# A change to a kernel

A Trainium2 kernel in raw Bass. Each change is traced through the code before it is run; then its result is given, and at the end why.

## The inputs

From the reference program:

~~~python
D_MODEL = 1024
BATCH = 1
SEQ = 256
DEPTH = 1
HEAD_DIM = 64
W_BR = D_MODEL // 2
N_BRANCH = 3
H_A = W_BR // HEAD_DIM
MOBA_BLOCK = 256
MOBA_TOPK = 3
MOBA_QCHUNK = 32
DIL_PAIRS = ((128, 1), (512, 4), (2048, 16))
N_DIL = len(DIL_PAIRS)
H_B = W_BR // HEAD_DIM
DIL_QCHUNK = 64
H_C = W_BR // HEAD_DIM
KV_C = 2
SWA_WINDOW = 128
N_BUCKETS = 32
REL_MAX_DIST = 2048
H_TOT = H_A + N_DIL * H_B + H_C
OFF_A = 0
OFF_B = H_A
OFF_C = H_A + N_DIL * H_B
EPS = 1e-6
NEG_INF = -1e30
SPLIT_SIZES = ([W_BR] * 4
               + [N_DIL * W_BR] * 3 + [W_BR]
               + [W_BR, KV_C * HEAD_DIM, KV_C * HEAD_DIM, W_BR]
               + [N_BRANCH * D_MODEL])
C_IN = int(sum(SPLIT_SIZES))
SPLIT_POINTS = [int(v) for v in np.cumsum(SPLIT_SIZES)[:-1]]
D_MIX = D_MODEL
ATTN_HEADS = (D_MIX // 2) // HEAD_DIM
ATTN_DIM = ATTN_HEADS * HEAD_DIM
CONV_DIM = D_MIX - ATTN_DIM
CONV_K = 3
IDX_HEADS = 8
IDX_DIM = 64
IDX_SCALE = (IDX_DIM ** -0.5) * (IDX_HEADS ** -0.5)
def setup_inputs(seed=0):
    out = dict(first_inputs(seed))
    for name, value in second_inputs(seed + 1).items():
        if name != "x":
            out[name + "_2"] = value
    return out
def setup_inputs(seed=0):
    import zlib
    import numpy as np
    out = dict(_drawn_inputs(seed))
    spreads = {}
    factors = {'ln_g': 3.984,
     'qk_g': 5.259,
     'sinks': 56.136,
     'norm1_g_2': 8.825,
     'q_norm_g_2': 64.0,
     'k_norm_g_2': 64.0,
     'kidx_norm_g_2': 48.888,
     'norm2_g_2': 8.0,
     'w_router_2': 3.931,
     'router_bias_2': 8.0,
     'w1_2': 3.971,
     'w3_2': 3.718,
     'w2_2': 3.7,
     'ws1_2': 3.541,
     'ws3_2': 3.36,
     'ws2_2': 3.353}
    for name, (base, spread) in spreads.items():
        noise = np.random.default_rng([zlib.crc32(name.encode()), seed]).standard_normal(out[name].shape)
        drawn = base * np.exp(spread * noise) if base else spread * noise
        out[name] = __import__('jax').numpy.asarray(drawn.astype(out[name].dtype))
    for name, factor in factors.items():
        out[name] = (out[name] * factor).astype(out[name].dtype)
    return out
~~~

## The kernel

This version passes the check below. Parts that the changes do not touch are left out, as marked.

~~~python
import math
import numpy as np
import concourse.bass as bass
# ... lines 4 to 9 stand in the diff
AX = mybir.AxisListType
P = 128
TOK = 256
NT = TOK // P
DM = 1024
KT = DM // P
HD = 64
W_BR = 512
WK = W_BR // P
# ... lines 19 to 21 left out
N_EXP = 64
ED = 256
FT = ED // P
TOP_KEYS = 64
SCALE = HD ** -0.5
IDX_SCALE = (64 ** -0.5) * (8 ** -0.5)
ROUTED = 2.5
NREL = 383
# ... lines 30 to 36 stand in the diff
    + [("k", 3584 + 512 * g, 512, 4 + 4 * g) for g in range(3)]
    + [("v", 5120 + 512 * g, 512, 512 + 512 * g) for g in range(3)]
    + [("silu", 6656, 512, 1)]
    + [("q", 7168, 512, 16), ("kv", 7680, 256, 16), ("silu", 7936, 512, 2)]
# ... lines 41 to 139 left out
RING = 3
# ... lines 141 to 152 left out
    JOBS.append(_key)
BANKED = [it for it in SCHEDULE if it[0] in ("proj", "branch", "out1", "proj2", "out2")]
USE = {it: n for n, it in enumerate(BANKED)}
HEADS = [it[1] for it in SCHEDULE if it[0] == "score"]
# ... lines 157 to 163 stand in the diff
        TURNS.append(_it)
    if _it[0] == "turn_branch":
        TURNS += [_it + (t,) for t in range(NT)]
    if _it[0] in ("turn_merged", "norm", "start"):
# ... lines 168 to 172 left out
TURN = {it: n for n, it in enumerate(TURNS)}
NORMED = [it for it in BANKED if (it[0] == "proj" and CHUNKS[it[1]][0] in ("q", "k", "kv"))
          or (it[0] == "proj2" and CHUNKS2[it[1]][0] in ("q2", "k2", "kiwi"))]
NTH_NORM = {it: n for n, it in enumerate(NORMED)}
GATED = [it for it in BANKED if it[0] == "proj" and CHUNKS[it[1]][0] in ("silu", "gate")]
NTH_GATE = {it: n for n, it in enumerate(GATED)}
# ... lines 179 to 185 stand in the diff
        def sb(name, shape, dt=F32, stack=ctx):
            return stack.enter_context(nc.sbuf_tensor(name, shape, dt))
        sems = {}
        def S(name):
            if name not in sems:
                sems[name] = ctx.enter_context(nc.semaphore(name))
# ... lines 192 to 198 stand in the diff
        ones = sb("ones", [P, P])
        x = sb("x", [P, NT, DM])
        xT = sb("xT", [P, KT, TOK])
        ln_g = sb("ln_g_cols", [P, 3, KT])
        qk_g = sb("qk_g_cols", [P, 6])
        q_scale = sb("q_scale", [P, 3])
        g2 = sb("g2", [P, 3, HD])
# ... lines 206 to 208 left out
        gate_bc = sb("gate_bc", [P, 2, DM])
        mod = sb("mod_cols", [P, 4, KT])
        ada_acc = sb("ada_acc", [P, 2, CH])
        sq = sb("squares", [P, CH])
# ... lines 213 to 215 left out
        L = sb("logits", [P, 2, 3, 386])
        PT = sb("probsT", [P, 2, 3, 384])
# ... lines 218 to 223 left out
        qn = sb("qn", [P, 2, CH])
        first = ExitStack()
        tabT = sb("tabT", [32, 40], F32, first)
        bias = sb("bias", [P, BIAS_SLOTS, 256], F32, first)
        qT = sb("qT", [P, N_QP, TOK], F32, first)
        kT = sb("kT", [P, N_KP, TOK], F32, first)
        V = sb("V", [P, NT, V_COLS], F32, first)
        O = sb("O", [P, 3, NT, W_BR], F32, first)
        OT = sb("OT", [P, WK, TOK], F32, first)
        G = sb("G", [P, NT, 3 * DM], F32, first)
        egate = sb("egate", [P, CH], F32, first)
# ... lines 235 to 284 stand in the diff
            if kind == "k8":
                return slot.rearrange("p (k n) -> p k n", k=KT)
            if kind == "k4":
                return slot.rearrange("p (k n) -> p k n", k=WK)
# ... lines 289 to 292 left out
            if kind == "up":
                return slot.rearrange("p (m k n) -> p m k n", m=2, k=KT)
            return slot[:, 0:FT * DM].rearrange("p (f n) -> p f n", f=FT)
# ... lines 296 to 299 left out
        def _(sp):
            d_rows = "(p k) n -> p k n"
            def load(j):
                kind, arg = JOBS[j][0], JOBS[j][1:]
                done = S(f"ring_loaded_{j % RING}")
                if j >= RING:
                    last = LAST_STEP[j - RING]
                    if last[0] == "ada":
                        sp.wait_ge(S("ada_summed"), last[1] + 1)
                    else:
                        sp.wait_ge(S("bank_full"), USE[last] + 1)
                if kind == "w_in":
                    _, c0, w, _ = CHUNKS[arg[0]]
                    src = a["w_in"][0].rearrange(d_rows, k=KT)[:, :, c0:c0 + w]
                    sp.dma_start(view(j, "kv" if w == 256 else "k8"), src).then_inc(done, 16)
                elif kind == "w_in_2":
                    _, c0, w, _ = CHUNKS2[arg[0]]
                    src = a["w_in_2"][0].rearrange(d_rows, k=KT)[:, :, c0:c0 + w]
                    sp.dma_start(view(j, "kiwi" if w == 72 else "k8"), src).then_inc(done, 16)
                elif kind == "w_ada":
                    src = a["w_ada_2"][0].rearrange(d_rows, k=KT)[:, :, CH * arg[0]:CH * arg[0] + CH]
                    sp.dma_start(view(j, "k8"), src).then_inc(done, 16)
                elif kind == "w_branch":
                    src = a["w_branch"][0, arg[0]].rearrange("(k p) n -> p k n", p=P)
                    sp.dma_start(view(j, "k4"), src).then_inc(done, 16)
                elif kind == "w_out":
                    src = a["w_out"][0].rearrange("(k p) n -> p k n", p=P)[:, :, CH * arg[0]:CH * arg[0] + CH]
                    sp.dma_start(view(j, "k8"), src).then_inc(done, 16)
                elif kind == "w_out_2":
                    src = a["w_out_2"][0].rearrange("(k p) n -> p k n", p=P)[:, :, CH * arg[0]:CH * arg[0] + CH]
                    sp.dma_start(view(j, "k8"), src).then_inc(done, 16)
                elif kind == "shared_up":
                    for m, name in enumerate(("ws1_2", "ws3_2")):
                        sp.dma_start(view(j, "up")[:, m], a[name][0].rearrange(d_rows, k=KT)).then_inc(done, 16)
                else:
                    sp.dma_start(view(j, "down"), a["ws2_2"][0].rearrange("(p f) n -> p f n", f=FT))\
                      .then_inc(done, 16)
            at = 0
            for it in SCHEDULE:
                if it[0] == "start":
                    for t in range(NT):
                        sp.dma_start(x[:, t, :], a["x"][0, t * P:(t + 1) * P, :]).then_inc(S(f"x_loaded_{t}"), 16)
                if it[0] == "score" and it[1] < 24:
                    for g, (_, _, _, _, row) in enumerate(units_of(it[1])):
                        u = UNIT[it[1], g]
                        if u == 0:
                            sp.wait_ge(S("rel_ready"), 1)
                            sp.dma_start(rel_dram, relrow).then_inc(S("rel_stored"), 16)
                            sp.wait_ge(S("rel_stored"), 16)
                        if u >= BIAS_SLOTS:
                            sp.wait_ge(S("logits"), u - BIAS_SLOTS + 1)
                        src = bass.AP(rel_dram.tensor, row * NREL_PAD, [[1, P], [1, 2 * P]])
                        sp.dma_start(bias[:, u % BIAS_SLOTS, :], src).then_inc(S(f"bias_loaded_{u % BIAS_SLOTS}"), 16)
                if it[0] in WEIGHTS_OF and (WEIGHTS_OF[it[0]], it[1]) == JOBS[at]:
                    load(at)
# ... lines 355 to 383 stand in the diff
                sp.dma_start(out[0, t * P:(t + 1) * P, :], x[:, t, :]).then_inc(S("out_stored"), 16)
            sp.wait_ge(S("out_stored"), 16 * NT)
        @block.gpsimd
        def _(gp):
            gp.memset(half_neg[:, :], -0.5).then_inc(S("half_neg_set"), 1)
            gp.memset(ones[:, :], 1.0).then_inc(S("ones_set"), 1)
            small = S("small_loaded")
            gp.dma_start(consts[:, :], a["c_square"]).then_inc(S("consts_loaded"), 16)
# ... lines 392 to 394 left out
            for i, name in enumerate(("ln_g", "norm1_g_2", "norm2_g_2")):
# ... lines 396 to 398 left out
            for h in range(2):
                gp.dma_start(qk_g[HD * h:HD * h + HD, :], a["qk_g"][0].rearrange("g d -> d g")).then_inc(small, 16)
            gp.dma_start(sinks[:, :], a["sinks"].to_broadcast([P, 8])).then_inc(small, 16)
            for i, name in enumerate(("q_norm_g_2", "k_norm_g_2", "kidx_norm_g_2")):
                gp.dma_start(g2[:, i, :], a[name].to_broadcast([P, HD])).then_inc(small, 16)
            for i, s in enumerate((2, 5)):
                gp.dma_start(gate_bc[:, i, :], a["b_ada_2"][0:1, s * DM:(s + 1) * DM].to_broadcast([P, DM])).then_inc(small, 16)
            gp.wait_ge(S("half_neg_set"), 1)
            def inverse_root(width, count, ready, nth, done):
                gp.wait_ge(S(ready), nth)
# ... lines 409 to 412 left out
                gp.tensor_tensor(rstd[:, 0:width], msum[:, 0:width], half_neg[:, 0:width], ALU.pow)\
                  .then_inc(S(done), 1)
            inverse_root.n = 0
            nx = 0
            for it in SCHEDULE:
# ... lines 418 to 424 left out
                if it[0] == "out1" and it[1:] == (1, 1):
                    gp.wait_ge(S("bank_free"), USE[it] + 1)
                    late = S("late_loaded")
                    gp.dma_start(pos_i[:, :], a["positions_2"][0].rearrange("(t p) -> p t", p=P)).then_inc(late, 16)
                    for j in range(3):
                        gp.dma_start(conv_w[:, j, :], a["conv_w_2"][0, j].rearrange("(k p) -> p k", p=P)).then_inc(late, 16)
                    gp.dma_start(w_router[:, :, :], a["w_router_2"][0].rearrange("(p k) n -> p k n", k=KT)).then_inc(late, 16)
                    gp.dma_start(rbias[:, :], a["router_bias_2"].to_broadcast([P, N_EXP])).then_inc(late, 16)
        @block.scalar
        def _(act):
# ... lines 435 to 441 left out
            for it in SCHEDULE:
# ... lines 443 to 471 left out
                if it[0] == "turn":
# ... lines 473 to 476 left out
                    src = turn_b[:, :].rearrange("p (b n) -> p b n", b=4)
                    if kind == "q":
                        br = 0 if dst < 4 else (1 if dst < 16 else 2)
                        act.wait_ge(S("q_scale_ready"), 2)
                        act.activation(qT[:, dst:dst + 4, t * P:(t + 1) * P], src, ACT.Copy,
                                       scale=q_scale[:, br:br + 1]).then_inc(S("turn_free"), 1)
# ... lines 483 to 505 left out
                if it[0] == "turn2":
                    for g in range(4):
                        for t in range(NT):
                            act.wait_ge(S("turned"), TURN[it + (g, t)] + 1)
                            nb = 4 if g < 3 else 1
                            act.activation(T2[:, 4 * g:4 * g + nb, t * P:(t + 1) * P],
                                           turn_b[:, 0:P * nb].rearrange("p (b n) -> p b n", b=nb), ACT.Copy,
                                           scale=SCALE if g == 0 else 1.0).then_inc(S("turn_free"), 1)
                if it[0] == "rope":
                    act.wait_ge(S("angles_ready"), 1)
                    act.activation(trig[:, :, :, :], ang[:, :, :, :], ACT.Sin).then_inc(S("trig_ready"), 1)
                if it[0] == "index":
# ... lines 518 to 522 left out
                    act.activation(relu[:, h % 2, :], score_b[h % 2][:, 0:384], ACT.Relu).then_inc(S("relu_done"), 1)
# ... lines 524 to 534 left out
                if it[0] == "flip":
# ... lines 536 to 538 left out
                    for g in range(ng):
                        u = UNIT[n, g]
                        act.wait_ge(S("flipped"), u + 1)
                        if i >= 2:
                            act.wait_ge(S("value_product"), 2 * (i - 1))
                        act.activation(PT[:, i % 2, g, :], flip_b[u % 2][:, 0:384], ACT.Copy).then_inc(S("probsT"), 1)
# ... lines 545 to 562 stand in the diff
            def x_scale(t):
                nonlocal n_scaled
                dve.wait_ge(S("x_rstd"), n_scaled + 1)
                dve.tensor_scalar(xn, x[:, t, :], rstd[:, 0:1], None, ALU.mult).then_inc(S("x_scaled"), 1)
                n_scaled += 1
            def bc(ap2, n):
                return ap2.unsqueeze(2).to_broadcast([ap2.shape[0], ap2.shape[1], n])
            n_gt = 0
            n_idx = 0
            for it in SCHEDULE:
                kind0 = it[0]
                if kind0 in ("start", "norm"):
# ... lines 575 to 582 left out
                    for t in range(NT):
                        x_scale(t)
                        for q in range(2):
                            dve.wait_ge(S("turned"), TURN[it + (t, q)] + 1)
                            src = turn_b[:, :].rearrange("p (b n) -> p b n", b=4)
                            if kind0 == "start":
                                dve.tensor_tensor(xT[:, 4 * q:4 * q + 4, t * P:(t + 1) * P], src,
                                                  bc(ln_g[:, 0, 4 * q:4 * q + 4], P), ALU.mult).then_inc(S("turn_free"), 1)
# ... lines 591 to 598 left out
                if kind0 == "start":
                    dve.wait_ge(S("c_exp"), 1)
                    dve.tensor_scalar(c_col[:, 1, :], c_col[:, 1, :], 1.0, None, ALU.add).then_inc(S("c_step"), 1)
# ... lines 602 to 819 left out
                    def chain(ins):
                        nonlocal k
                        ins.then_inc(step, 1)
                        k += 1
                        dve.wait_ge(step, k)
# ... lines 825 to 857 left out
                if kind0 == "index":
# ... lines 859 to 861 left out
                    for t, (lo, w) in enumerate(((0, P), (P, 2 * P))):
                        o = score[:, lo:lo + w]
                        r = relu[:, h % 2, lo:lo + w]
                        done = S("index_half" if t == 0 else "index_added")
# ... lines 866 to 871 left out
                if kind0 == "topk":
                    step = S("topk_step")
                    k = 0
                    def chain(ins):
                        nonlocal k
                        ins.then_inc(step, 1)
                        k += 1
                        dve.wait_ge(step, k)
# ... lines 880 to 894 left out
                if kind0 == "router":
                    step = S("router_step")
                    k = 0
                    def chain(ins):
                        nonlocal k
                        ins.then_inc(step, 1)
                        k += 1
                        dve.wait_ge(step, k)
# ... lines 903 to 906 left out
                    dve.scalar_tensor_tensor(out=rarg[:, 1], in0=rarg[:, 0], scalar=2.0, in1=z, op0=ALU.mult,
                                             op1=ALU.subtract)\
                       .then_inc(S("router_args"), 1)
                    dve.wait_ge(S("router_exp"), 1)
                    chain(dve.tensor_scalar(rexp[:, 1], rexp[:, 1], 1.0, None, ALU.add))
                    chain(dve.reciprocal(rexp[:, 1], rexp[:, 1]))
                    chain(dve.tensor_tensor(sig[:, :, :], rexp[:, 0], rexp[:, 1], ALU.mult))
                    chain(dve.tensor_tensor(sel[:, :, :], sig[:, :, :],
                                            rbias[:, :].unsqueeze(1).to_broadcast([P, NT, N_EXP]), ALU.add))
                    for t in range(NT):
                        chain(dve.max(top8[:, t, :], sel[:, t, :]))
                        chain(dve.match_replace(out=sel[:, t, :], in_to_replace=top8[:, t, :], in_values=sel[:, t, :],
                                                imm_value=TAKEN))
                    chain(dve.tensor_scalar(sel[:, :, :], sel[:, :, :], TAKEN / 2, None, ALU.is_lt))
# ... lines 921 to 959 stand in the diff
                    tmp = qn[:, hf, :]
                    o = x[:, t, hf * CH:hf * CH + CH]
                    dve.tensor_tensor(tmp, acc_b[2 * t + hf][:, :], gate_bc[:, 1, hf * CH:hf * CH + CH], ALU.mult)\
                       .then_inc(S("final_step"), 1)
                    dve.wait_ge(S("final_step"), 2 * t + hf + 1)
                    dve.tensor_tensor(o, o, tmp, ALU.add).then_inc(S("out_ready"), 1)
        @block.tensor
        def _(pe):
# ... lines 968 to 974 left out
            for it in SCHEDULE:
# ... lines 976 to 979 left out
                if kind0 in ("start", "norm"):
                    base = {("start",): 0, ("norm", 0): NT, ("norm", 1): 2 * NT}[it]
                    for t in range(NT):
                        pe.wait_ge(S("x_scaled"), base + t + 1)
                        for q in range(2):
                            turn_bank(TURN[it + (t, q)])
                            for b in range(4):
                                k = 4 * q + b
                                mm = pe.transpose(turn_b[:, b * P:(b + 1) * P], xn[:, k:DM:KT], ident)
                            mm.then_inc(S("turned"), 1)
# ... lines 990 to 993 left out
                if kind0 == "proj":
# ... lines 995 to 1004 left out
                    for k in range(KT):
                        mm = pe.matmul(ps[:, 0:w], xT[:, k, t * P:(t + 1) * P], wv[:, k, :], start=(k == 0), stop=(k == KT - 1))
                    mm.then_inc(S("bank_full"), 1)
                if kind0 == "proj2":
# ... lines 1009 to 1018 left out
                    if kind in ("xc", "cg", "bg"):
                        for q in range(2):
                            ct = 2 * t + q
                            for k in range(KT):
                                mm = pe.matmul(ps[:, q * TOK:(q + 1) * TOK], wv[:, k, ct * P:(ct + 1) * P], xT[:, k, :],
                                               start=(k == 0), stop=(k == KT - 1))
                    else:
                        for k in range(KT):
                            mm = pe.matmul(ps[:, 0:w], xT[:, k, t * P:(t + 1) * P], wv[:, k, :], start=(k == 0), stop=(k == KT - 1))
                    mm.then_inc(S("bank_full"), 1)
                if kind0 in ("branch", "out1", "out2"):
                    n = USE[it]
                    ps = use_bank(n)
                    if kind0 == "branch":
                        _, i, hf, t = it
# ... lines 1034 to 1135 left out
                if kind0 == "flip":
                    n = it[1]
                    i = HEADS.index(n)
                    for g in range(len(units_of(n)) if n < 24 else 1):
# ... lines 1140 to 1143 left out
                        for b, lo in enumerate((0, P + 1, 2 * P + 1)):
                            mm = pe.transpose(flip_b[u % 2][:, b * P:(b + 1) * P], L[:, i % 2, g, lo:lo + P], ident)
                        mm.then_inc(S("flipped"), 1)
                if kind0 == "value":
# ... lines 1148 to 1160 left out
                    for t in range(NT):
                        o = value_b[:, 128 * (i % 2) + 64 * t:128 * (i % 2) + 64 * t + 64]
                        parts = [(g, kb) for g in range(ng) for kb in range(t + 1)]
                        for z, (g, kb) in enumerate(parts):
# ... lines 1165 to 1167 left out
                            mm = pe.matmul(o, PT[:, i % 2, g, lo:lo + P], v, start=(z == 0), stop=(z == len(parts) - 1))
                        mm.then_inc(S("value_product"), 1)
                if kind0 == "router":
                    pe.wait_ge(S("turn_free"), TURN["norm", 1, 1, 1] + 1)
                    pe.wait_ge(S("late_loaded"), 16 * N_LATE)
                    for t in range(NT):
                        for k in range(KT):
                            mm = pe.matmul(turn_b[:, N_EXP * t:N_EXP * t + N_EXP], xT[:, k, t * P:(t + 1) * P], w_router[:, k, :],
                                           start=(k == 0), stop=(k == KT - 1))
                    mm.then_inc(S("router_product"), 1)
            def up(w1, w3, f):
                for m, w in enumerate((w1, w3)):
                    for k in range(KT):
                        mm = pe.matmul(up_b[f][:, m * TOK:(m + 1) * TOK], w[:, k, f:ED:FT], xT[:, k, :],
                                       start=(k == 0), stop=(k == KT - 1))
                mm.then_inc(S(f"up_{f}"), 1)
            def down(w2, f, first_of_all):
                for t in range(NT):
                    for hf in range(2):
                        mm = pe.matmul(acc_b[2 * t + hf][:, :], hT[:, f, t * P:(t + 1) * P], w2[:, f, hf * CH:hf * CH + CH],
                                       start=first_of_all, stop=False, skip_group_check=True)
                return mm
            j = JOB["shared_up",]
            job_ready(pe, j)
            pe.wait_ge(S("probsT"), len(UNITS))
            wv = view(j, "up")
            for f in range(FT):
# ... lines 1195 to 1236 stand in the diff
    large = np.minimum(16 + (ratio * np.float32(16)).astype(np.int32), 31)
    return np.where(dist < 16, dist, large)
def shape_constants():
    sq = np.zeros((P, C_N), np.float32)
    p = np.arange(P)[:, None]
# ... lines 1242 to 1250 stand in the diff
    for row in range(40):
        ok = dist >= 0
        if 8 <= row < 32:
# ... lines 1254 to 1257 left out
        mask[row] = np.where(ok, 0.0, NEG)
    return {"c_square": sq, "c_hot": hot, "c_mask": mask}
# ... lines 1260 to 1269 left out
    for name, value in given.items():
# ... lines 1271 to 1277 left out
~~~

## The check

Each version is built for the chip and then run in the instruction-level simulator with its race detector on. The run must end, and the outputs must be finite and agree with the reference within bounds. A version can fail by a data race, a semaphore race, a deadlock, NaN or inf, wrong values, a read of memory that it has not written, or a refusal by the build. The simulator fills memory that was never written with NaN and refuses most reads of bytes that still belong to an earlier tile.

## Change 1, to the kernel above

~~~diff
--- before.py
+++ after.py
@@ -4,6 +4,7 @@
 from concourse import mybir
 from contextlib import ExitStack
 F32 = mybir.dt.float32
+F32R = mybir.dt.float32r
 I32 = mybir.dt.int32
 ALU = mybir.AluOpType
 ACT = mybir.ActivationFunctionType
@@ -30,7 +31,9 @@
 NREL_PAD = 384
 CH = 512
 N_ADA = 6 * DM // CH
-C_ID, C_CAUS, C_FREQ, C_TRI, C_IOTA, C_COL, C_N = 0, 128, 384, 392, 456, 520, 521
+C_ID, C_CAUS, C_FREQ, C_TRI, C_IOTA, C_THR_ROW = 0, 128, 384, 392, 520, 648
+C_COL, C_EXP, C_THR, C_N = 776, 777, 778, 779
+FAR = 1000.0
 CHUNKS = (
     [("q", 0, 512, 0), ("k", 512, 512, 0), ("v", 1024, 512, 0), ("silu", 1536, 512, 0)]
     + [("q", 2048 + 512 * g, 512, 4 + 4 * g) for g in range(3)]
@@ -157,7 +160,7 @@
 UNITS = [(n, g) for n in HEADS for g in range(len(units_of(n)) if n < 24 else 1)]
 UNIT = {ng: u for u, ng in enumerate(UNITS)}
 N_BIAS = sum(n < 24 for n, _ in UNITS)
-BIAS_SLOTS = 6
+BIAS_SLOTS = 5
 TURNS = []
 for _it in SCHEDULE:
     if _it[0] == "turn":
@@ -179,7 +182,8 @@
 ESLOTS = 3
 N_SMALL = 16
 N_LATE = 6
-ELOADS = 4
+NV = 2 * N_EXP
+MAX_WORK = N_EXP + TOK * 8 // (P + 1)
 def build(nc, a, out):
     ctx = ExitStack()
     with ctx:
@@ -192,7 +196,8 @@
             return sems[name]
         ctx.enter_context(nc.allow_non_contiguous_dma(reason="small vectors onto partitions"))
         rel_dram = nc.dram_tensor("rel_rows", (40, NREL_PAD), F32, kind="Internal").ap()
-        gate_dram = nc.dram_tensor("expert_gates", (N_EXP, TOK), F32, kind="Internal").ap()
+        place_rows = nc.dram_tensor("place_rows", (NV, TOK), F32, kind="Internal").ap()
+        place_cols = nc.dram_tensor("place_cols", (P, NV, 2 * NT), F32, kind="Internal").ap()
         ring = sb("ring", [P, RING, 4096])
         consts = sb("consts", [P, C_N])
         ident = consts[:, C_ID:C_ID + P]
@@ -235,50 +240,66 @@
         sinks = sb("sinks", [P, 8], F32, first)
         first.close()
         second = ExitStack()
-        pos_i = sb("pos_i", [P, NT], I32, second)
-        pos = sb("pos", [P, NT], F32, second)
-        ang = sb("ang", [P, NT, 2, 8], F32, second)
-        turns_f = sb("turns_f", [P, NT, 2, 8], F32, second)
-        turns_i = sb("turns_i", [P, NT, 2, 8], I32, second)
-        wrap = sb("wrap", [P, NT, 2, 8], F32, second)
-        trig = sb("trig", [P, NT, 2, 8], F32, second)
-        R = sb("rows2", [P, NT, 26, HD], F32, second)
-        rt = sb("rope_tmp", [P, 4, 25, 8], F32, second)
-        wi = sb("wi", [P, NT, 8], F32, second)
-        V2 = sb("V2", [P, NT, CH], F32, second)
-        T2 = sb("T2", [P, 13, TOK], F32, second)
-        relu = sb("relu", [P, 2, 384], F32, second)
-        score = sb("score", [P, 384], F32, second)
-        top8 = sb("top8", [P, 2, 8], F32, second)
-        selmask = sb("selmask", [P, 384], F32, second)
-        xcT = sb("xcT", [P, WK, TOK], F32, second)
-        uT = sb("uT", [P, WK, TOK + 2], F32, second)
-        cv = sb("cv", [P, TOK], F32, second)
-        conv_w = sb("conv_w_cols", [P, 3, WK], F32, second)
-        O2 = sb("O2", [P, NT, W_BR], F32, second)
-        mixT = sb("mixT", [P, KT, TOK], F32, second)
         w_router = sb("w_router", [P, KT, N_EXP], F32, second)
         rbias = sb("router_bias", [P, N_EXP], F32, second)
-        sig = sb("sig", [P, NT, N_EXP], F32, second)
         rarg = sb("rarg", [P, 2, NT, N_EXP], F32, second)
         rexp = sb("rexp", [P, 2, NT, N_EXP], F32, second)
+        sig = sb("sig", [P, NT, N_EXP], F32, second)
         sel = sb("sel", [P, NT, N_EXP], F32, second)
+        taken = sb("taken", [P, NT, NV], F32, second)
+        ranks = sb("ranks", [P, NT, NV], F32, second)
+        pcol = sb("pcol", [P, NV, 2 * NT], F32, second)
+        prow = sb("prow", [NV, TOK], F32, second)
         gsum = sb("gsum", [P, NT], F32, second)
-        gT = sb("gT", [N_EXP, TOK], F32, second)
-        used = sb("used", [N_EXP, 1], F32, second)
-        place = sb("place", [N_EXP, 1], F32, second)
-        order = sb("order", [N_EXP, N_EXP], F32, second)
-        elist = sb("elist", [1, N_EXP + 1 + ESLOTS], I32, second)
-        hT = sb("hT", [P, FT, TOK], F32, second)
-        hs = sb("hs", [P, FT, TOK], F32, second)
-        gb = sb("gate_rows", [P, ESLOTS, TOK], F32, second)
-        own = sb("expert_w", [P, 6144], F32, second)
+        used = sb("used", [NV, 1], F32, second)
+        place = sb("place", [NV, 1], F32, second)
+        order = sb("order", [NV, NV], F32, second)
+        top8 = sb("top8", [P, 2, 8], F32, second)
+        work = sb("work", [1, 1 + 2 * NV], I32, second)
+        mixer = ExitStack()
+        pos_i = sb("pos_i", [P, NT], I32, mixer)
+        conv_w = sb("conv_w_cols", [P, 3, WK], F32, mixer)
+        pos = sb("pos", [P, NT], F32, mixer)
+        ang = sb("ang", [P, NT, 2, 8], F32, mixer)
+        turns_f = sb("turns_f", [P, NT, 2, 8], F32, mixer)
+        turns_i = sb("turns_i", [P, NT, 2, 8], I32, mixer)
+        wrap = sb("wrap", [P, NT, 2, 8], F32, mixer)
+        trig = sb("trig", [P, NT, 2, 8], F32, mixer)
+        R = sb("rows2", [P, NT, 26, HD], F32, mixer)
+        rt = sb("rope_tmp", [P, 4, 25, 8], F32, mixer)
+        wi = sb("wi", [P, NT, 8], F32, mixer)
+        V2 = sb("V2", [P, NT, CH], F32, mixer)
+        T2 = sb("T2", [P, 13, TOK], F32, mixer)
+        relu = sb("relu", [P, 2, 384], F32, mixer)
+        score = sb("score", [P, 384], F32, mixer)
+        selmask = sb("selmask", [P, 384], F32, mixer)
+        xcT = sb("xcT", [P, WK, TOK], F32, mixer)
+        uT = sb("uT", [P, WK, TOK + 2], F32, mixer)
+        cv = sb("cv", [P, TOK], F32, mixer)
+        O2 = sb("O2", [P, NT, W_BR], F32, mixer)
+        mixT = sb("mixT", [P, KT, TOK], F32, mixer)
+        mixer.close()
+        moe = ExitStack()
+        hs = sb("hs", [P, FT, TOK], F32, moe)
+        hT = sb("hT", [P, FT, TOK], F32, moe)
+        x_hi = sb("x_hi", [P, NT, KT, P], F32R, moe)
+        x_lo = sb("x_lo", [P, NT, KT, P], F32R, moe)
+        xe = sb("x_block", [P, KT, P], F32, moe)
+        col3 = sb("block_cols", [P, ESLOTS, 2 * NT], F32, moe)
+        row3 = sb("block_rows", [P, ESLOTS, TOK], F32, moe)
+        pick = sb("pick", [P, ESLOTS, NT, P], F32R, moe)
+        put = sb("put", [P, ESLOTS, TOK], F32R, moe)
+        gcol = sb("block_gates", [P, 1], F32, moe)
+        y_hi = sb("y_hi", [P, DM], F32R, moe)
+        y_lo = sb("y_lo", [P, DM], F32R, moe)
+        own = sb("expert_w", [P, 6144], F32, moe)
+        moe.close()
+        second.close()
         flat = ring[:, :, :].rearrange("p r n -> p (r n)")
         ew = [own[:, :], flat[:, 0:6144], flat[:, 6144:12288]]
-        second.close()
         bank = [ctx.enter_context(nc.psum_tensor(f"bank{i}", [P, 512], F32)) for i in range(8)]
         proj_b, score_b, flip_b, value_b, turn_b = bank[0:2], bank[2:4], bank[4:6], bank[6], bank[7]
-        acc_b, up_b = bank[0:4], bank[4:6]
+        acc_b, up_b, y_b = bank[0:4], bank[4:6], bank[6:8]
         block = ctx.enter_context(nc.Block())
         def view(j, kind):
             slot = ring[:, j % RING, :]
@@ -355,29 +376,37 @@
                     at += 1
             for j in range(at, len(JOBS)):
                 load(j)
-            sp.wait_ge(S("gT_ready"), 1)
-            sp.dma_start(gate_dram, gT[:, :]).then_inc(S("gates_stored"), 16)
-            sp.wait_ge(S("gates_stored"), 16)
-            sp.wait_ge(S("elist_ready"), 2)
-            n_used = sp.value_load(elist[0:1, 0:1], min_val=0, max_val=N_EXP)
+            sp.wait_ge(S("rows_turned"), 1)
+            sp.dma_start(place_rows, prow[:, :]).then_inc(S("places_stored"), 16)
+            sp.dma_start(place_cols, pcol[:, :, :]).then_inc(S("places_stored"), 16)
+            sp.wait_ge(S("places_stored"), 32)
+            sp.wait_ge(S("work_ready"), 2)
+            n_work = sp.value_load(work[0:1, 0:1], min_val=0, max_val=MAX_WORK)
+            def load_block(i, r):
+                v = sp.value_load(work[0:1, bass.ds(i + 1 + NV, 1)], min_val=0, max_val=NV - 1)
+                done = S(f"block_loaded_{r}")
+                sp.dma_start(col3[:, r, :].unsqueeze(1), place_cols[:, bass.ds(v, 1), :]).then_inc(done, 16)
+                sp.dma_start(row3[:, r, :], place_rows[bass.ds(v, 1), :].to_broadcast([P, TOK])).then_inc(done, 16)
             def load_expert(i, r):
-                e = sp.value_load(elist[0:1, bass.ds(i + 1, 1)], min_val=0, max_val=N_EXP - 1)
-                done = S(f"expert_loaded_{r}")
+                e = sp.value_load(work[0:1, bass.ds(i + 1, 1)], min_val=0, max_val=N_EXP - 1)
                 for m, name in enumerate(("w1_2", "w3_2")):
                     src = a[name][0].rearrange("e (p k) n -> p e (k n)", k=KT)[:, bass.ds(e, 1), :]
-                    sp.dma_start(ew[r][:, 2048 * m:2048 * m + 2048].unsqueeze(1), src).then_inc(done, 16)
+                    sp.dma_start(ew[r][:, 2048 * m:2048 * m + 2048].unsqueeze(1), src).then_inc(S(f"up_loaded_{r}"), 16)
                 src = a["w2_2"][0].rearrange("e (p f) n -> p e (f n)", f=FT)[:, bass.ds(e, 1), :]
-                sp.dma_start(ew[r][:, 4096:6144].unsqueeze(1), src).then_inc(done, 16)
-                sp.dma_start(gb[:, r, :], gate_dram[bass.ds(e, 1), :].to_broadcast([P, TOK])).then_inc(done, 16)
+                sp.dma_start(ew[r][:, 4096:6144].unsqueeze(1), src).then_inc(S(f"down_loaded_{r}"), 16)
             for r in range(ESLOTS):
                 if r == 1:
                     sp.wait_ge(S("shared_done"), 1)
-                with sp.If(n_used > r):
+                with sp.If(n_work > r - 1):
+                    load_block(r, r)
+                with sp.If(n_work > r):
                     load_expert(r, r)
-            with sp.Fori(1, -(-N_EXP // ESLOTS)) as m:
+            with sp.Fori(1, -(-MAX_WORK // ESLOTS)) as m:
                 for r in range(ESLOTS):
-                    with sp.If(n_used > m * ESLOTS + r):
-                        sp.wait_ge(S("expert_done"), (m - 1) * ESLOTS + r + 1)
+                    with sp.If(n_work > m * ESLOTS + r - 1):
+                        sp.wait_ge(S("block_done"), (m - 1) * ESLOTS + r + 1)
+                        load_block(m * ESLOTS + r, r)
+                    with sp.If(n_work > m * ESLOTS + r):
                         load_expert(m * ESLOTS + r, r)
             for t in range(NT):
                 sp.wait_ge(S("out_ready"), 2 * t + 2)
@@ -545,18 +574,37 @@
                 if it[0] == "router":
                     act.wait_ge(S("router_args"), 2)
                     act.activation(rexp[:, :, :, :], rarg[:, :, :, :], ACT.Exp).then_inc(S("router_exp"), 1)
-            def silu_part(f, wait_on, value):
-                act.wait_ge(wait_on, value)
+            for k in range(KT // 2):
+                for t in range(NT):
+                    n = 2 * k + t
+                    act.wait_ge(S("h2_turned"), n + 1)
+                    act.activation(x_hi[:, t, 2 * k:2 * k + 2, :],
+                                   y_b[t][:, 0:2 * P].rearrange("p (b n) -> p b n", b=2), ACT.Copy)\
+                       .then_inc(S("x_hi_ready"), 1)
+            for f in range(FT):
+                act.wait_ge(S(f"up_{f}"), 1)
                 act.activation(hs[:, f, :], up_b[f][:, 0:TOK], ACT.Silu).then_inc(S(f"silu_{f}"), 1)
-            for f in range(FT):
-                silu_part(f, S(f"up_{f}"), 1)
-            act.wait_ge(S("elist_ready"), 2)
-            n_used = act.value_load(elist[0:1, 0:1], min_val=0, max_val=N_EXP)
-            with act.Fori(0, N_EXP) as i:
-                with act.If(n_used > i):
+            def copy_block(nth, q):
+                act.wait_ge(S(f"gathered_{q}"), nth)
+                act.activation(xe[:, 4 * q:4 * q + 4, :], up_b[q][:, :].rearrange("p (b n) -> p b n", b=4), ACT.Copy)\
+                   .then_inc(S(f"block_ready_{q}"), 1)
+            for q in range(2):
+                copy_block(1, q)
+            act.wait_ge(S("work_ready"), 2)
+            n_work = act.value_load(work[0:1, 0:1], min_val=0, max_val=MAX_WORK)
+            with act.Fori(0, MAX_WORK) as i:
+                with act.If(n_work > i):
                     for f in range(FT):
                         act.wait_ge(S(f"h_ready_{f}"), i + 1)
-                        silu_part(f, S(f"up_{f}"), i + 2)
+                        act.wait_ge(S(f"up_{f}"), i + 2)
+                        act.activation(hs[:, f, 0:P], up_b[f][:, 0:P], ACT.Silu).then_inc(S(f"silu_{f}"), 1)
+                    copy_block(i + 2, 0)
+                    for hf in range(2):
+                        act.wait_ge(S(f"down_{hf}"), i + 1)
+                        act.wait_ge(S("gates_gathered"), i + 1)
+                        act.activation(y_hi[:, hf * CH:(hf + 1) * CH], y_b[hf][:, :], ACT.Copy, scale=gcol[:, 0:1])\
+                           .then_inc(S(f"y_hi_{hf}"), 1)
+                    copy_block(i + 2, 1)
         @block.vector
         def _(dve):
             n_scaled = 0
@@ -921,39 +969,74 @@
                     chain(dve.tensor_tensor(sig[:, :, :], sig[:, :, :], sel[:, :, :], ALU.mult))
                     chain(dve.tensor_reduce(gsum[:, :], sig[:, :, :], AX.X, ALU.add))
                     chain(dve.reciprocal(gsum[:, :], gsum[:, :]))
-                    for t in range(NT):
-                        ins = dve.tensor_scalar(sig[:, t, :], sig[:, t, :], gsum[:, t:t + 1], ROUTED, ALU.mult, ALU.mult)
-                        ins.then_inc(S("gates_ready"), 1)
-                    dve.wait_ge(S("gates_turned"), 1)
-                    dve.tensor_copy(gT[:, :], bank[6][0:N_EXP, 0:TOK]).then_inc(S("gT_ready"), 1)
-                    dve.wait_ge(S("gT_ready"), 1)
-                    chain(dve.tensor_reduce(used[:, :], gT[:, :], AX.X, ALU.max))
-                    dve.tensor_scalar(used[:, :], used[:, :], 0.0, None, ALU.is_gt).then_inc(S("used_ready"), 1)
+                    for j in range(2):
+                        ins = dve.tensor_copy(taken[:, :, N_EXP * j:N_EXP * j + N_EXP], sel[:, :, :])
+                        ins.then_inc(S("taken_ready"), 1)
+                    for t in range(NT):
+                        for j in range(2):
+                            chain(dve.tensor_scalar(pcol[:, N_EXP * j:N_EXP * j + N_EXP, NT + t], sig[:, t, :],
+                                                    gsum[:, t:t + 1], ROUTED, ALU.mult, ALU.mult))
+                    dve.wait_ge(S("ranked"), 1)
+                    counted = y_b[0][:, 2 * NV:2 * NV + 1]
+                    dve.tensor_scalar(used[:, :], counted, consts[:, C_THR:C_THR + 1], None, ALU.is_gt)\
+                       .then_inc(S("used_ready"), 1)
+                    for t in range(NT):
+                        chain(dve.tensor_tensor(ranks[:, t, :], y_b[0][:, NV * t:NV * t + NV],
+                                                consts[:, C_THR_ROW:C_THR_ROW + NV], ALU.subtract))
+                        chain(dve.tensor_tensor(ranks[:, t, :], ranks[:, t, :], taken[:, t, :], ALU.mult))
+                        dve.tensor_scalar(ranks[:, t, :], ranks[:, t, :], -FAR, None, ALU.add)\
+                           .then_inc(S("ranks_ready"), 1)
                     dve.wait_ge(S("places_counted"), 1)
-                    chain(dve.tensor_copy(place[:, :], bank[7][0:N_EXP, 0:1]))
+                    chain(dve.tensor_copy(place[:, :], y_b[1][:, 0:1]))
                     dve.wait_ge(S("used_ready"), 1)
-                    dve.tensor_scalar(order[:, :], consts[0:N_EXP, C_IOTA:C_IOTA + N_EXP], place[:, 0:1],
+                    dve.tensor_scalar(order[:, :], consts[:, C_IOTA:C_IOTA + NV], place[:, 0:1],
                                       used[:, 0:1], ALU.is_equal, ALU.mult).then_inc(S("order_ready"), 1)
+                    dve.wait_ge(S("ranks_ready"), NT)
+                    for t in range(NT):
+                        chain(dve.tensor_copy(pcol[:, :, t], ranks[:, t, :]))
+                    dve.wait_ge(S("ranks_turned"), 1)
+                    dve.tensor_copy(prow[:, :], y_b[0][:, 0:TOK]).then_inc(S("rows_turned"), 1)
                     dve.wait_ge(S("list_product"), 1)
-                    dve.tensor_copy(elist[0:1, 1:N_EXP + 1], bank[6][0:1, 0:N_EXP]).then_inc(S("elist_ready"), 1)
-                    dve.tensor_copy(elist[0:1, 0:1], bank[6][0:1, N_EXP:N_EXP + 1])\
-                       .then_inc(S("elist_ready"), 1)
+                    dve.tensor_copy(work[0:1, 1:1 + 2 * NV], y_b[1][0:1, 0:2 * NV]).then_inc(S("work_ready"), 1)
+                    dve.tensor_copy(work[0:1, 0:1], y_b[1][0:1, 2 * NV:2 * NV + 1]).then_inc(S("work_ready"), 1)
+            for k in range(KT // 2):
+                for t in range(NT):
+                    n = 2 * k + t
+                    dve.wait_ge(S("x_hi_ready"), n + 1)
+                    sl = x_hi[:, t, 2 * k:2 * k + 2, :]
+                    dve.tensor_tensor(x_lo[:, t, 2 * k:2 * k + 2, :],
+                                      y_b[t][:, 0:2 * P].rearrange("p (b n) -> p b n", b=2), sl.bitcast(F32),
+                                      ALU.subtract).then_inc(S("x_lo_ready"), 1)
             for f in range(FT):
                 dve.wait_ge(S(f"silu_{f}"), 1)
                 dve.tensor_tensor(hT[:, f, :], hs[:, f, :], up_b[f][:, TOK:2 * TOK], ALU.mult).then_inc(S(f"h_ready_{f}"), 1)
-            dve.wait_ge(S("elist_ready"), 2)
-            n_used = dve.value_load(elist[0:1, 0:1], min_val=0, max_val=N_EXP)
-            with dve.Fori(0, -(-N_EXP // ESLOTS)) as m:
+            def make_picks(r, loads):
+                dve.wait_ge(S(f"block_loaded_{r}"), loads)
+                dve.tensor_tensor(pick[:, r], consts[:, C_IOTA:C_IOTA + P].unsqueeze(1).to_broadcast([P, NT, P]),
+                                  bc(col3[:, r, 0:NT], P), ALU.is_equal).then_inc(S("pick_ready"), 1)
+                dve.tensor_scalar(put[:, r, :], row3[:, r, :], consts[:, C_COL:C_COL + 1], None, ALU.is_equal)\
+                   .then_inc(S("put_ready"), 1)
+            make_picks(0, 32)
+            dve.wait_ge(S("work_ready"), 2)
+            n_work = dve.value_load(work[0:1, 0:1], min_val=0, max_val=MAX_WORK)
+            with dve.Fori(0, -(-MAX_WORK // ESLOTS)) as m:
                 for r in range(ESLOTS):
                     i = m * ESLOTS + r
-                    with dve.If(n_used > i):
-                        dve.wait_ge(S(f"expert_loaded_{r}"), 16 * ELOADS * (m + 1))
+                    with dve.If(n_work > i):
+                        make_picks((r + 1) % ESLOTS, 32 * (m + 1 + (r + 1) // ESLOTS))
+                        dve.wait_ge(S("up_0"), i + 2)
+                        dve.tensor_copy(gcol[:, :], up_b[0][:, 2 * P:2 * P + 1]).then_inc(S("gates_gathered"), 1)
                         for f in range(FT):
                             dve.wait_ge(S(f"silu_{f}"), i + 2)
-                            dve.tensor_tensor(hs[:, f, :], hs[:, f, :], gb[:, r, :], ALU.mult).then_inc(S(f"gated_{f}"), 1)
-                            dve.wait_ge(S(f"gated_{f}"), i + 1)
-                            dve.tensor_tensor(hT[:, f, :], hs[:, f, :], up_b[f][:, TOK:2 * TOK], ALU.mult)\
+                            dve.tensor_tensor(hT[:, f, 0:P], hs[:, f, 0:P], up_b[f][:, P:2 * P], ALU.mult)\
                                .then_inc(S(f"h_ready_{f}"), 1)
+                        dve.wait_ge(S("gates_gathered"), i + 1)
+                        for hf in range(2):
+                            dve.wait_ge(S(f"y_hi_{hf}"), i + 1)
+                            c = slice(hf * CH, (hf + 1) * CH)
+                            dve.scalar_tensor_tensor(out=y_lo[:, c], in0=y_b[hf][:, :], scalar=gcol[:, 0:1],
+                                                     in1=y_hi[:, c].bitcast(F32), op0=ALU.mult, op1=ALU.subtract)\
+                               .then_inc(S(f"y_lo_{hf}"), 1)
             dve.wait_ge(S("experts_summed"), 1)
             for t in range(NT):
                 for hf in range(2):
@@ -1195,42 +1278,95 @@
                 up(wv[:, 0], wv[:, 1], f)
             pe.wait_ge(S("bank_free"), len(BANKED))
             pe.wait_ge(S("logits"), len(UNITS))
-            pe.wait_ge(S("gates_ready"), NT)
+            pe.wait_ge(S("taken_ready"), 2)
             pe.wait_ge(S("valued"), 64)
+            tri = consts[:, C_TRI:C_TRI + P]
+            pe.matmul(y_b[0][:, 0:NV], tri, taken[:, 0, :], start=True, stop=True)
+            pe.matmul(y_b[0][:, NV:2 * NV], ones[:, :], taken[:, 0, :], start=True, stop=False)
+            pe.matmul(y_b[0][:, NV:2 * NV], tri, taken[:, 1, :], start=False, stop=True)
             for t in range(NT):
-                mm = pe.transpose(bank[6][0:N_EXP, t * P:(t + 1) * P], sig[:, t, :], ident)
-            mm.then_inc(S("gates_turned"), 1)
+                mm = pe.matmul(y_b[0][:, 2 * NV:2 * NV + 1], taken[:, t, :], ones[:, 0:1], start=(t == 0), stop=(t == 1))
+            mm.then_inc(S("ranked"), 1)
             pe.wait_ge(S("used_ready"), 1)
             pe.wait_ge(S("router_exp"), 1)
-            pe.matmul(bank[7][0:N_EXP, 0:1], consts[0:N_EXP, C_TRI:C_TRI + N_EXP], used[:, :], start=True, stop=True)\
-              .then_inc(S("places_counted"), 1)
+            pe.matmul(y_b[1][:, 0:1], tri, used[:, :], start=True, stop=True).then_inc(S("places_counted"), 1)
+            pe.wait_ge(S("ranks_ready"), NT)
+            for t in range(NT):
+                mm = pe.transpose(y_b[0][:, t * P:(t + 1) * P], ranks[:, t, :], ident)
+            mm.then_inc(S("ranks_turned"), 1)
             pe.wait_ge(S("order_ready"), 1)
-            pe.matmul(bank[6][0:1, 0:N_EXP], consts[0:N_EXP, C_COL:C_COL + 1], order[:, :], start=True, stop=True)
-            pe.matmul(bank[6][0:1, N_EXP:N_EXP + 1], used[:, :], ones[0:N_EXP, 0:1], start=True, stop=True)\
+            pe.matmul(y_b[1][0:1, 0:NV], consts[:, C_EXP:C_EXP + 1], order[:, :], start=True, stop=True)
+            pe.matmul(y_b[1][0:1, NV:2 * NV], consts[:, C_COL:C_COL + 1], order[:, :], start=True, stop=True)
+            pe.matmul(y_b[1][0:1, 2 * NV:2 * NV + 1], used[:, :], ones[:, 0:1], start=True, stop=True)\
               .then_inc(S("list_product"), 1)
+            pe.wait_ge(S("work_ready"), 2)
+            for k in range(KT // 2):
+                for t in range(NT):
+                    if k >= 1:
+                        pe.wait_ge(S("x_lo_ready"), 2 * (k - 1) + t + 1)
+                    for b in range(2):
+                        mm = pe.transpose(y_b[t][:, b * P:(b + 1) * P], xT[:, 2 * k + b, t * P:(t + 1) * P], ident)
+                    mm.then_inc(S("h2_turned"), 1)
             j = JOB["shared_down",]
             job_ready(pe, j)
             for f in range(FT):
                 pe.wait_ge(S(f"h_ready_{f}"), 1)
                 mm = down(view(j, "down"), f, f == 0)
             mm.then_inc(S("shared_done"), 1)
-            pe.wait_ge(S("elist_ready"), 2)
-            n_used = pe.value_load(elist[0:1, 0:1], min_val=0, max_val=N_EXP)
-            with pe.Fori(0, -(-N_EXP // ESLOTS)) as m:
+            def gather(r, q):
+                for b in range(4):
+                    for z, part in enumerate((x_hi, x_lo)):
+                        for t in range(NT):
+                            mm = pe.matmul(up_b[q][:, b * P:(b + 1) * P], part[:, t, 4 * q + b, :], pick[:, r, t, :],
+                                           start=(z == 0 and t == 0), stop=(z == 1 and t == 1))
+                mm.then_inc(S(f"gathered_{q}"), 1)
+            pe.wait_ge(S("x_lo_ready"), KT)
+            pe.wait_ge(S("pick_ready"), 1)
+            for q in range(2):
+                gather(0, q)
+            n_work = pe.value_load(work[0:1, 0:1], min_val=0, max_val=MAX_WORK)
+            with pe.Fori(0, -(-MAX_WORK // ESLOTS)) as m:
                 for r in range(ESLOTS):
                     i = m * ESLOTS + r
-                    with pe.If(n_used > i):
-                        pe.wait_ge(S(f"expert_loaded_{r}"), 16 * ELOADS * (m + 1))
+                    nxt = (r + 1) % ESLOTS
+                    with pe.If(n_work > i):
                         w1 = ew[r][:, 0:2048].rearrange("p (k n) -> p k n", k=KT)
                         w3 = ew[r][:, 2048:4096].rearrange("p (k n) -> p k n", k=KT)
                         w2 = ew[r][:, 4096:6144].rearrange("p (f n) -> p f n", f=FT)
+                        pe.wait_ge(S("block_ready_0"), i + 1)
+                        for t in range(NT):
+                            pe.matmul(up_b[0][:, 2 * P:2 * P + 1], pick[:, r, t, :].bitcast(F32),
+                                      col3[:, r, NT + t:NT + t + 1], start=(t == 0), stop=(t == 1))
+                        pe.wait_ge(S(f"up_loaded_{r}"), 32 * (m + 1))
+                        pe.wait_ge(S("block_ready_1"), i + 1)
                         for f in range(FT):
-                            up(w1, w3, f)
-                        for f in range(FT):
-                            pe.wait_ge(S(f"h_ready_{f}"), i + 2)
-                            mm = down(w2, f, False)
-                        mm.then_inc(S("expert_done"), 1)
-            pe.matmul(bank[6][0:1, 0:1], ones[:, 0:1], ones[:, 0:1], start=True, stop=True).then_inc(S("experts_summed"), 1)
+                            for b, w in enumerate((w1, w3)):
+                                for k in range(KT):
+                                    mm = pe.matmul(up_b[f][:, b * P:(b + 1) * P], w[:, k, f:ED:FT], xe[:, k, :],
+                                                   start=(k == 0), stop=(k == KT - 1))
+                            mm.then_inc(S(f"up_{f}"), 1)
+                        pe.wait_ge(S("pick_ready"), i + 2)
+                        pe.wait_ge(S("h_ready_0"), i + 2)
+                        pe.wait_ge(S("gates_gathered"), i + 1)
+                        gather(nxt, 0)
+                        pe.wait_ge(S(f"down_loaded_{r}"), 16 * (m + 1))
+                        pe.wait_ge(S("h_ready_1"), i + 2)
+                        for hf in range(2):
+                            for f in range(FT):
+                                mm = pe.matmul(y_b[hf][:, :], hT[:, f, 0:P], w2[:, f, hf * CH:hf * CH + CH],
+                                               start=(f == 0), stop=(f == FT - 1))
+                            mm.then_inc(S(f"down_{hf}"), 1)
+                        gather(nxt, 1)
+                        pe.wait_ge(S("put_ready"), i + 1)
+                        for hf in range(2):
+                            pe.wait_ge(S(f"y_lo_{hf}"), i + 1)
+                            for t in range(NT):
+                                for part in (y_hi, y_lo):
+                                    mm = pe.matmul(acc_b[2 * t + hf][:, :], put[:, r, t * P:(t + 1) * P],
+                                                   part[:, hf * CH:hf * CH + CH], start=False, stop=False,
+                                                   skip_group_check=True)
+                        mm.then_inc(S("block_done"), 1)
+            pe.matmul(y_b[0][0:1, 0:1], ones[:, 0:1], ones[:, 0:1], start=True, stop=True).then_inc(S("experts_summed"), 1)
 def rel_bucket(dist):
     dist = np.maximum(dist, 0)
     ratio = (np.log(np.maximum(dist, 1).astype(np.float32) / np.float32(16)) / np.float32(math.log(2048 / 16)))
@@ -1242,9 +1378,12 @@
     sq[:, C_ID:C_ID + P] = np.eye(P)
     sq[:, C_CAUS:C_CAUS + 2 * P] = np.where(P + p - np.arange(2 * P)[None, :] >= 0, 0.0, NEG)
     sq[:, C_FREQ:C_FREQ + 8] = (np.float32(500000.0) ** (-np.arange(8, dtype=np.float32) / np.float32(8)))[None, :]
-    sq[:N_EXP, C_TRI:C_TRI + N_EXP] = np.arange(N_EXP)[:, None] < np.arange(N_EXP)[None, :]
-    sq[:, C_IOTA:C_IOTA + N_EXP] = np.arange(N_EXP)[None, :]
+    sq[:, C_TRI:C_TRI + P] = p < np.arange(P)[None, :]
+    sq[:, C_IOTA:C_IOTA + P] = np.arange(P)[None, :]
+    sq[:, C_THR_ROW:C_THR_ROW + NV] = P * (np.arange(NV)[None, :] // N_EXP) - FAR
     sq[:, C_COL] = np.arange(P)
+    sq[:, C_EXP] = np.arange(P) % N_EXP
+    sq[:, C_THR] = P * (np.arange(P) // N_EXP)
     dist = np.arange(NREL_PAD) - 127
     hot = (np.arange(32)[:, None] == rel_bucket(dist)[None, :]).astype(np.float32)
     mask = np.zeros((40, NREL_PAD), np.float32)
~~~

### Trace

1. Hunks in order.
 - `F32R` is added.
 - The constant columns are laid out anew (`C_TRI` still 392, `C_IOTA` 520, `C_THR_ROW` 648, `C_COL` 776, `C_N` 779).
 - `BIAS_SLOTS` goes from 6 to 5; `NV` = 128, `MAX_WORK` = 64 + 2048//129 = 79.
 - DRAM `place_rows` and `place_cols` replace `gate_dram`.
 - `second` is split: `mixer` closes and `moe` takes its bytes; `y_b = bank[6:8]`.
 - SP loads blocks and experts under `block_loaded_r`, `up_loaded_r`, `down_loaded_r`.
 - ACT makes `x_hi`, `xe`, `hs`, `y_hi`.
 - DVE makes `taken`, `ranks`, `pcol`, `prow`, `work`, `x_lo`, `pick`, `put`, `gcol`, `y_lo`.
 - PE ranks tokens, gathers, runs the expert block and scatters into `acc_b`.
 - The constants are refilled.

2. Constants. 392+128=520, 520+128=648, 648+128=776, then three single columns: `C_N` = 779, no overlap. `tri[p, n]` is p < n, so `tri` as lhsT gives an exclusive prefix count. These fills match their readers.

3. Space. `consts` grows by 258*4 = 1032 B and `bias` drops by 1024 B, so `first` ends about 8 B higher before any padding; its total cannot be formed from the printed lines. The new second part is about 12.1 KB plus the larger of `mixer` (about 62 KB) and `moe` (about 68.6 KB), below the old list, which kept `own`, `gb`, `hT` and `hs` beside the mixer tensors. No overflow is shown.

4. Are mixer bytes still live when `moe` is written? `x_hi` is written after `h2_turned`, which follows PE's `work_ready` wait. `own` is loaded after `work_ready`. `hs` is written after `up_0`, which needs the final `xT`, hence out2 and all mixer work. `w_router`, `rbias`, `pos_i` and `conv_w` load after `bank_free` of the last out1, six DMAs = `N_LATE`. Closed.

5. Ranking. `y_b[0]` columns 0:128 hold `tri^T taken0`; columns 128:256 hold `ones^T taken0 + tri^T taken1`; column 256 holds counts. Each group ends before the next `start`, so clearing the bank's bits harms nothing. `used` is count > 0 for v < 64 and > 128 for the rest. `ranks` = (rank - 128j + 1000)*taken - 1000: rank-128j where taken, -1000 elsewhere. Rank 130 gives 130 in j=0 (no match with 0..127) and 2 in j=1. Right.

6. PSUM reuse there. PE transposes into `y_b[0]` only after `ranks_ready` 2 and `used_ready`. PE rewrites `y_b[1]` after `order_ready`, which DVE issues after chaining `place`. The `prow` copy of `y_b[0]` precedes both `work_ready` increments on DVE, and the Trainium skill states VectorE's queue is strict FIFO; PE waits `work_ready` 2 before the `x_hi` transposes. Closed.

7. Stores. `pcol` gates and ranks are chained with waits before `prow` is issued with `rows_turned`; SP waits that, stores both, waits 32, and only then reads DRAM. Who writes `pcol`? Columns NT+t from `sig`, columns t from `ranks`: all four filled.

8. The list. `order` is zero past the last place, so the sentinel block n_work reads v = 0, in bounds. `work` has 257 entries; the largest index is 79+1+128 = 208. Fine.

9. x split. PE for k>=1 waits `x_lo_ready` 2(k-1)+t+1, so DVE has finished with `y_b[t]`; DVE waits `x_hi_ready` n+1, so ACT and DVE are serial on that bank. Counts run to 8 = KT. Good.

10. Block loop. i=0: DVE waits `block_loaded_1` 32; SP loads block 1 after `shared_done`, which needs nothing from block 0. i=2: slot 0, count 32*(0+1+1)=64; SP loads block 3 after `block_done` 1. Last i=n_work-1: SP loads block n_work because `n_work > i` holds. The wait is reached each time, so no deadlock shows.

11. Is `pick[(r+1)%3]` or `put` rewritten too early? The slot was last used by block i-2; the load of block i+1 waits `block_done` i-1, and DVE waits that load. `ew[r]` is likewise reloaded only after `block_done`. Semaphore counts (32 up, 16 down per trip) cannot mix trips for the same reason.

12. `xe`, `hs`, `hT`, `y_hi`, `gcol`. `copy_block(i+2, 0)` waits `gathered_0` i+2, issued after both `up` loops; the Trainium skill states matmuls complete in program order. `hT` for block i is written after `silu` i+2, after `up_f`, after the previous down. `y_hi` waits `down_hf`, later than the previous scatter. `gcol` is rewritten after DVE waited both `y_hi_hf`. Closed.

13. Bank `up_b[0]`: the gate column 256 is written after `block_ready_0` i+1, the ups follow, and `gather(nxt, 0)` waits `h_ready_0` and `gates_gathered`. PE never meets a reader there. But after `up_0` i+2, does DVE's `gcol` copy overlap ACT's `Silu` on the same bank? Nothing orders them: both wait only on `up_0` (ACT also on the older `h_ready_0`). The Trainium skill says ACT and DVE reads in one bank and quadrant collide on silicon. Both are reads, so there is no data race by content; whether the check counts read against read does not follow from the lines. This stays open.

14. Values and legality. Gather sums `x_hi` + `x_lo` times a 0/1 matrix; unused slots give zero, and `put` is zero for them. `y_lo` = y*g - `y_hi`. F32R is paired with F32R, and the gate matmul uses bitcast F32 with F32. `y_lo` takes one PSUM input. `acc_b` accumulates without `start` after the shared product. Both halves of the reference's gate (`gsum`, `ROUTED`) remain in `pcol`.

15. Weighing: every data hazard closes; the riskiest new access is the `gcol` copy beside ACT's silu, where PE's rewrite is closed by `pe.wait_ge(S("gates_gathered"), i + 1)` and only the read-read overlap remains. The forecast is a pass, with a bank conflict as the main alternative.

Verdict before the run: it passes the check (chance of passing: 69 in 100).

### Result

The version failed with a data race.

~~~text
PsumBankConflict: PSUM bank conflict (core 0): Activation READ(bank4) and the earlier DVE READ(bank4) both use PSUM bank 4, partitions 0-31, and nothing orders them: the earlier instruction is DVE instruction #735 and engine Activation is only synchronized with DVE instructions through #731.
Prior Instruction I-2942 : DVE TensorCopy wait:S[up_0]>=R[DVE_tmp_2939] out=[dt.float32@block_gates_set:[[1, 128], [1, 1]]] in=[dt.float32@bank4_set+256:[[512, 128], [1, 1]]]  update:S[gates_gathered]++1
Current Instruction I-1299 : ACT Activation wait:S[up_0]>=R[Activation_tmp_1296] out=[dt.float32@hs_set:[[512, 128], [1, 128]]] in=[dt.float32@bank4_set:[[512, 128], [1, 128]], 0, 1, 0] func=ActivationFunctionType.Silu  update:S[silu_0]++1
~~~

## Trying a fix

Step 13 found it: I-2942, DVE's `gcol` copy (#735), and I-1299, ACT's `Silu` on `hs`, read bank 4 on `up_0` alone, with ACT synchronized only through DVE #731. ACT must wait on `gates_gathered` before its first `Silu`; `up_b[1]` has no such copy.

~~~diff
--- before.py
+++ after.py
@@ -595,4 +595,5 @@
             with act.Fori(0, MAX_WORK) as i:
                 with act.If(n_work > i):
+                    act.wait_ge(S("gates_gathered"), i + 1)
                     for f in range(FT):
                         act.wait_ge(S(f"h_ready_{f}"), i + 1)
~~~

`gates_gathered` reaches i + 1 when the copy completes, so `Silu` then reads bank 4 alone, and DVE's product already waits for `silu_0`. The copy needs `up_0` and the next block's load, which rests on `block_done` of block i - 1, so no cycle forms. ACT already waited for this same count later. The other shared banks have orders of their own, `silu_1`, `y_hi_hf`, `gathered_q` and `x_hi_ready` among them. The remaining risk is a hidden second fault or a value error. Chance of passing: 83 in 100.

The patched version passed the check.

The pass confirms that the conflict on bank 4 is gone; it does not test a chip, on which the patched version was not run. The patch cures the fault and gives up the overlap of the `gcol` copy with the first `Silu`. DVE issues the copy after `make_picks` for the next block, so the first `Silu` now also waits for that block's load, a wait that it did not have before. ACT's later `gates_gathered` wait stays, now redundant. The forecast's "`block_done` of block i - 1" is false: the next block's load waits for count i - 1, which block i - 2 completes.

## Why change 1 failed

Two engines on one PSUM bank and quadrant need an order even when both read and their columns differ: the Trainium skill's PSUM page says so for the chip, and the check applies it. Before the change DVE touched `up_b[f]` only after `silu_f`, so ACT had finished reading. On a chip, the page reports that reads which overlap raise the error and mostly return wrong data.

The trace in hindsight. Step 13 reached the right pair and bank, then left it open: "whether the check counts read against read does not follow from the lines". It had just cited the skill's rule that such reads collide. The result counts the PSUM bank conflict as a data race, though the check's list of failures does not name bank conflicts. "No data race by content" was the wrong test. Two waits on `up_0` with no edge between the readers already decided the case, so step 15's pass went against step 13's own facts.

Step 3's `moe` total is off: the printed shapes give 66,612 B, not about 68.6 KB, which does not change its conclusion.

Step 6 rests on VectorE's strict FIFO queue: PE does not wait on `rows_turned`, but the `prow` copy comes before both `work_ready` increments in DVE's order. PE's write there follows a DVE read, so the VectorE page's warning about a read after a write does not apply. The patched version keeps those lines and passed, which settles nothing about a chip.

To carry over. When a change adds an access to a PSUM bank on one engine, list every access that another engine makes to the same bank and quadrant, whichever semaphore releases it, and require an order between the two even where both are reads of different columns.
